# A change to a kernel

A Trainium2 kernel in raw Bass. Each change is traced through the code before it is run; then its result is given, and at the end why.

## The inputs

From the reference program:

~~~python
D_MODEL = 1024
BATCH = 1
SEQ = 256
DEPTH = 1
CHUNK = 64
CONV_W = D_MODEL // 2
CONV_K = 3
N_HEADS = 8
HEAD_DIM = 64
ATT_W = N_HEADS * HEAD_DIM
IDX_HEADS = 4
IDX_DIM = 64
IDX_TOPK = 256
IDX_SCALE = (IDX_HEADS * IDX_DIM) ** -0.5
SPLIT_SIZES = (CONV_W, CONV_W, CONV_W,
               ATT_W, ATT_W, ATT_W,
               IDX_HEADS * IDX_DIM, IDX_DIM, IDX_HEADS,
               D_MODEL, D_MODEL)
IN_W = sum(SPLIT_SIZES)
N_EXPERTS = 32
TOP_K = 4
D_FF = D_MODEL
SWIGLU_LIMIT = 7.0
SWIGLU_ALPHA = 1.702
EXPERT_BLOCK = 256
EPS = 1e-6
kernel_name = 'hybrid_conv_dsa_moe_adaln_block'
_drawn_inputs = setup_inputs
def setup_inputs(seed: int = 0) -> dict:
    key = jax.random.key(seed)
    ks = jax.random.split(key, 20)
    f32 = jnp.float32
    def dense(k, shape, fan_in):
        return jax.random.normal(k, shape, f32) * fan_in ** -0.5
    def gain(k, shape):
        return 1.0 + 0.1 * jax.random.normal(k, shape, f32)
    def bias(k, shape, s):
        return s * jax.random.normal(k, shape, f32)
    L = DEPTH
    return {
        'x': jax.random.normal(ks[0], (BATCH, SEQ, D_MODEL), f32),
        'c': jax.random.normal(ks[1], (BATCH, D_MODEL), f32),
        'w_ada': dense(ks[2], (L, D_MODEL, 6 * D_MODEL), D_MODEL),
        'b_ada': bias(ks[3], (L, 6 * D_MODEL), 0.02),
        'norm1_g': gain(ks[4], (L, D_MODEL)),
        'w_in': dense(ks[5], (L, D_MODEL, IN_W), D_MODEL),
        'conv_w': dense(ks[6], (L, CONV_K, CONV_W), CONV_K),
        'q_norm_g': gain(ks[7], (L, HEAD_DIM)),
        'k_norm_g': gain(ks[8], (L, HEAD_DIM)),
        'w_conv_out': dense(ks[9], (L, CONV_W, D_MODEL), CONV_W),
        'w_attn_out': dense(ks[10], (L, ATT_W, D_MODEL), ATT_W),
        'w_o': dense(ks[11], (L, D_MODEL, D_MODEL), D_MODEL),
        'norm2_g': gain(ks[12], (L, D_MODEL)),
        'w_router': dense(ks[13], (L, D_MODEL, N_EXPERTS), D_MODEL),
        'b_router': bias(ks[14], (L, N_EXPERTS), 0.01),
        'w_gate_up': dense(ks[15], (L, N_EXPERTS, D_MODEL, 2 * D_FF), D_MODEL),
        'b_gate_up': bias(ks[16], (L, N_EXPERTS, 2 * D_FF), 0.02),
        'w_down': dense(ks[17], (L, N_EXPERTS, D_FF, D_MODEL), D_FF),
        'b_down': bias(ks[18], (L, N_EXPERTS, D_MODEL), 0.02),
    }
def setup_inputs(seed=0):
    import zlib
    import numpy as np
    out = dict(_drawn_inputs(seed))
    spreads = {}
    factors = {'q_norm_g': 3.949, 'k_norm_g': 4.021, 'b_router': 3.2, 'b_gate_up': 8.0, 'b_down': 8.0}
    for name, (base, spread) in spreads.items():
        noise = np.random.default_rng([zlib.crc32(name.encode()), seed]).standard_normal(out[name].shape)
        drawn = base * np.exp(spread * noise) if base else spread * noise
        out[name] = __import__('jax').numpy.asarray(drawn.astype(out[name].dtype))
    for name, factor in factors.items():
        out[name] = (out[name] * factor).astype(out[name].dtype)
    return out
~~~

## The kernel

This version passes the check below. Parts that the changes do not touch are left out, as marked.

~~~python
from contextlib import ExitStack
import concourse.bass as bass
from concourse import mybir
F32 = mybir.dt.float32
BF16 = mybir.dt.bfloat16
I32 = mybir.dt.int32
U32 = mybir.dt.uint32
ALU = mybir.AluOpType
ACT = mybir.ActivationFunctionType
AX_X = mybir.AxisListType.X
P = 128
D = 1024
T = 256
NT = T // P
KC = D // P
CONV = 512
HEADS = 8
HD = 64
# ... lines 19 to 22 left out
EXPERTS = 32
ROUTE = 4
# ... lines 25 to 28 left out
EPS = 1e-6
# ... lines 30 to 32 left out
BANK = 512
# ... lines 34 to 48 left out
JOBS = (["qi", "kiwi", "q0", "q1", "k0", "k1", "v0", "v1", "xin0", "xin1", "gc0", "gc1", "mod4", "mod5", "gb0", "gb1",
         "mod6", "mod7", "ga0", "ga1", "ga2", "ga3", "mod8", "mod9", "gB0", "gB1", "gB2", "gB3", "mod10", "mod11"]
        + [f"pa{n}" for n in range(4)] + [f"pb{n}" for n in range(4)] + [f"wo{n}" for n in range(4)])
JOB = {name: i for i, name in enumerate(JOBS)}
UNITS = 2 * 4
FIRST_UNIT_JOB = JOB["xin0"]
def hybrid_block(nc, x, c, w_ada, b_ada, norm1_g, w_in, conv_w, q_norm_g, k_norm_g, w_conv_out, w_attn_out, w_o,
                 norm2_g, w_router, b_router, w_gate_up, b_gate_up, w_down, b_down, out):
    with ExitStack() as ctx:
        def sb(name, shape, dt=F32):
            return ctx.enter_context(nc.sbuf_tensor(name, shape, dt))
        def sem(name):
            return ctx.enter_context(nc.semaphore(name))
        ps = ctx.enter_context(nc.psum_tensor("ps", [P, 8, BANK], F32))
        ring = sb("ring", [P, RING, SLOT])
        xs = sb("xs", [P, NT, D])
        modacc = sb("modacc", [P, 2, D])
        featT = sb("featT", [P, 2048])
        work = sb("work", [P, 4096])
        g1_row = sb("g1_row", [P, D])
        a2_row = sb("a2_row", [P, D])
        sh2_row = sb("sh2_row", [P, D])
        g2_row = sb("g2_row", [P, D])
        prod = sb("prod", [P, BANK])
        iota = sb("iota", [P, T])
        ident = sb("ident", [P, P])
# ... lines 75 to 80 stand in the diff
        br = sb("br", [1, EXPERTS])
        vec = sb("vec", [P, 64])
        rank = sb("rank", [P, NT, EXPERTS])
        gate = sb("gate", [P, NT, EXPERTS])
        counts = sb("counts", [1, EXPERTS], I32)
# ... lines 86 to 91 left out
        v_tok = ov[:, 6144:7168].rearrange("p (i n) -> p i n", i=NT)
        yA = ov[:, 4096:5120].rearrange("p (c t) -> p c t", t=T)
        qT = ov[:, 7168:8192].rearrange("p (c t) -> p c t", t=T)
        kT = ov[:, 8192:9216].rearrange("p (c t) -> p c t", t=T)
        qiT = ov[:, 9216:9728].rearrange("p (c t) -> p c t", t=T)
        kiT = ov[:, 9728:9984]
        gains = ov[:, 9984:10112].rearrange("p (a d) -> p a d", a=2)
# ... lines 99 to 107 stand in the diff
        am = work[:, 1536:2048].rearrange("p (i s) -> p i s", i=NT)
        sq = work[:, 2048:2560]
        lg = work[:, 2048:3072].rearrange("p (b h s) -> p b h s", b=2, h=2)
        pT = work[:, 3072:4096].rearrange("p (b h s t) -> p b h s t", b=2, h=2, s=2)
        h2 = work[:, 0:2048].rearrange("p (i n) -> p i n", i=NT)
        bd = work[0:EXPERTS, 2048:3072]
        bias3 = work[0:96, 3072:4096].bitcast(BF16)
        bias_raw = modacc[0:96, :, :].rearrange("p i n -> p (i n)")
        part = [modacc[:, 0, :].bitcast(BF16).rearrange("p (i n) -> p i n", i=NT),
                modacc[:, 1, :].bitcast(BF16).rearrange("p (i n) -> p i n", i=NT),
                g1_row[:, :].bitcast(BF16).rearrange("p (i n) -> p i n", i=NT)]
        gT = prod[0:EXPERTS, 0:T]
# ... lines 120 to 133 left out
        silu_c = vec[:, 0:8]
# ... lines 135 to 138 left out
        ms = vec[:, 40:42]
        rstd = vec[:, 42:44]
# ... lines 141 to 143 left out
        hs = sb("hs", [P, 32])
        rt = sb("rt", [P, 64])
# ... lines 146 to 154 stand in the diff
        x_in = sem("x_in")
# ... lines 156 to 163 stand in the diff
        consts = sem("consts")
        dve_step = sem("dve_step")
# ... lines 166 to 175 left out
        mod_summed = sem("mod_summed")
# ... lines 177 to 179 left out
        job_done = sem("job_done")
# ... lines 181 to 201 left out
        x1_ready = sem("x1_ready")
        sumsq2 = sem("sumsq2")
        ms2_done = sem("ms2_done")
        std2_done = sem("std2_done")
        h2_ready = sem("h2_ready")
        h2_T = sem("h2_T")
        h2T_dve = sem("h2T_dve")
        h2T_act = sem("h2T_act")
        part0 = sem("part0")
        rest0 = sem("rest0")
        part1 = sem("part1")
        parts_ready = sem("parts_ready")
        router_done = sem("router_done")
        top_ready = sem("top_ready")
        top_exp = sem("top_exp")
        mask_b_ready = sem("mask_b_ready")
        gates_ready = sem("gates_ready")
        rank_done = sem("rank_done")
        gate_T = sem("gate_T")
        gT_ready = sem("gT_ready")
# ... lines 222 to 238 left out
        main_sems = (onehot_ready, sg_ready, gathered, xg_ready, gu_done, glu_ready, lin_ready, prod_ready,
# ... lines 240 to 247 left out
        GLU, LIN, AUX, YB = 4, 5, 6, 7
        MORE_PASSES = range(1, T // SLOTS)
        def slot(item):
            return ring[:, ITEM[item] % FRONT_RING, :]
# ... lines 252 to 254 left out
        def turns(eng, body):
            body(0, 0)
            with eng.Fori(0, (EXPERTS - 2) // 3) as group:
                for j in range(3):
                    body(1 + j, group)
            body(EXPERTS - 1, 0)
# ... lines 261 to 266 stand in the diff
                    if was[0] == "ada":
                        sp.wait_ge(ada_steps, KC * (was[1] + 1))
                    else:
                        sp.wait_ge(w_used, PE_ITEMS.index(was) + 1)
# ... lines 271 to 286 left out
            def load_expert(first, group):
# ... lines 288 to 306 left out
                if first == 0:
                    sp.wait_ge(merged, 4)
            turns(sp, load_expert)
            for i in range(NT):
                sp.wait_ge(fin_ready, i + 1)
                sp.dma_start(out[0, i * P:(i + 1) * P, :], xs[:, i, :]).then_inc(out_done, 16)
            sp.wait_ge(out_done, 16 * NT)
        @block.gpsimd
        def _(pool):
            pool.memset(ident[:], 0.0).then_inc(consts, 1)
# ... lines 317 to 325 stand in the diff
                               pattern=[[1, P]], channel_multiplier=-1).then_inc(consts, 1)
# ... lines 327 to 339 stand in the diff
            pool.wait_ge(gu_bias_in, 48)
            pool.wait_ge(pv_done, UNITS)
            n = 0
            for r in range(3):
                rs = slice(32 * r, 32 * r + 32)
                for step in range(r + 1):
                    if step:
                        pool.tensor_tensor(bias_raw[rs, :], bias_raw[rs, :], bias3[rs, :], ALU.subtract)\
                            .then_inc(bias_steps, 1)
                        n += 1
                        pool.wait_ge(bias_steps, n)
# ... lines 351 to 356 stand in the diff
            def step(ins):
# ... lines 358 to 372 stand in the diff
            for i in range(NT):
                act.activation(featT[:, 0:D], xs[:, i, :], ACT.Square, accum_out=ms[:, i:i + 1]).then_inc(sumsq1, 1)
                act.wait_ge(sumsq1, i + 1)
            act.wait_ge(ms1_done, 1)
            act.activation(rstd[:, :], ms[:, :], ACT.Sqrt).then_inc(std1_done, 1)
            act.wait_ge(xT_done, 1)
            act.wait_ge(mod1_ready, 1)
# ... lines 380 to 385 stand in the diff
                act.activation(dst, ps[:, 4 + j % 2, :], func, scale=scale).then_inc(bank_read[j % 2], 1)
            def fold(ap):
                return ap.rearrange("p c t -> p (c t)")
            job_copy("qi", fold(qiT))
            j = JOB["kiwi"]
            act.wait_ge(job_done, j + 1)
            step(act.activation(kiT, ps[:, 5, 0:T], ACT.Copy))
            act.activation(vec[:, 32:40], ps[:, 5, T:T + 8], ACT.Copy, scale=IDX_SCALE).then_inc(bank_read[1], 1)
# ... lines 394 to 400 left out
                                   ACT.Relu).then_inc(relu_done, 1)
            for i in range(NT):
# ... lines 403 to 412 stand in the diff
                               ACT.Copy).then_inc(qkT_ready, 1)
            def softmax_exp(u):
                i, w = u // 4, P * (u // 4 + 1)
                act.wait_ge(max_ready, u + 1)
                for h in range(2):
                    act.activation(lg[:, u % 2, h, 0:w], lg[:, u % 2, h, 0:w], ACT.Exp, bias=neg_max[:, u % 2, h:h + 1],
                                   accum_out=row_sum[:, u % 2, h:h + 1]).then_inc(exp_done, 1)
# ... lines 420 to 432 left out
            for name in JOBS[FIRST_UNIT_JOB:JOB["pa0"]]:
# ... lines 434 to 451 left out
                    probs_T_copy(k // 2)
                if k % 2 == 0 and k // 2 < UNITS:
# ... lines 454 to 474 stand in the diff
                               bias=rt[:, 24 + i:25 + i], accum_out=rt[:, 26 + i:27 + i]).then_inc(top_exp, 1)
            def evacuate_gather(sems, dst, v):
                act.wait_ge(sems[2], v)
                act.activation(dst, ps[:, AUX, :], ACT.Copy).then_inc(sems[3], 1)
# ... lines 479 to 488 left out
            def expert(first, group):
# ... lines 490 to 500 left out
                if first < EXPERTS - 1:
                    evacuate_gather(main_sems, xg, e + 2)
                evacuate_transposes(main_sems, sgT, e + 1)
# ... lines 504 to 506 left out
        def _(dve):
            n_step = [0]
            def step(ins):
                n_step[0] += 1
# ... lines 511 to 524 stand in the diff
            dve.tensor_copy(small[:, 0:28], ps[:, 7, 0:28]).then_inc(rows_out, 1)
            dve.wait_ge(sig_c_done, 1)
            dve.wait_ge(rows_out, 1)
            dve.tensor_tensor(silu_c, small[:, 0:8], sig_c, ALU.mult).then_inc(silu_done, 1)
            dve.wait_ge(silu_done, 1)
            dve.wait_ge(sumsq1, 2)
            dve.tensor_scalar(ms[:, :], ms[:, :], 1.0 / D, EPS, ALU.mult, ALU.add).then_inc(ms1_done, 1)
# ... lines 532 to 546 left out
            for i in range(NT):
# ... lines 548 to 551 left out
                for h in range(1, IDX_HEADS):
                    ins = dve.scalar_tensor_tensor(out=s, in0=relu[:, h % 2, h // 2, 0:w], scalar=wi[:, i, h:h + 1],
# ... lines 554 to 613 left out
            for name in JOBS[FIRST_UNIT_JOB:JOB["pa0"]]:
                j = JOB[name]
                n = int(name[-1])
                bank = ps[:, 4 + j % 2, :]
# ... lines 618 to 649 left out
            for n in range(4):
# ... lines 651 to 654 left out
                dve.wait_ge(job_done, j + 1)
                dve.wait_ge(bank_read[jg % 2], jg // 2 + 1)
                dve.tensor_tensor(s, ps[:, 4 + j % 2, :], s, ALU.mult).then_inc(bank_read[j % 2], 1)
# ... lines 658 to 664 stand in the diff
                dve.wait_ge(job_done, j + 1)
                if n:
                    dve.wait_ge(x1_ready, n)
# ... lines 668 to 725 stand in the diff
                ins.then_inc(sems[0], 1)
            def build_scatter(sems, e, lo):
                for i in range(NT):
                    ins = dve.tensor_scalar(sg[:, i], iota[:, lo].unsqueeze(1).broadcast_to([P, 2, SLOTS]),
                                            rank[:, i, bass.ds(e, 1)], gate[:, i, bass.ds(e, 1)], ALU.is_equal, ALU.mult)
                ins.then_inc(sems[1], 1)
            def pick_expert(e):
                dve.tensor_copy(pick_e[0:96, :], pick[:, bass.ds(e, 1)].broadcast_to([96, SLOTS])).then_inc(pick_ready, 1)
            def swiglu(sems, v):
# ... lines 735 to 743 left out
                dve.tensor_tensor(act_v, lin, sig, ALU.mult).then_inc(sems[9], 1)
            def evacuate_y(sems, bank, dst, v):
                dve.wait_ge(sems[13], v)
# ... lines 747 to 755 stand in the diff
                e = dve.snap(first + 3 * group)
                count = dve.value_load(counts[0:1, bass.ds(e, 1)])
# ... lines 758 to 761 left out
                with dve.If(count > SLOTS):
                    with dve.Fori(1, T // SLOTS) as p:
                        with dve.If(count > p * SLOTS):
# ... lines 765 to 770 left out
                            evacuate_y(more_sems, AUX, y_o, v)
                            dve.reg_add(more, more, 1)
                buffers_free()
                if first < EXPERTS - 1:
                    build_onehot(main_sems, e + 1, first_places)
                build_scatter(main_sems, e, first_places)
# ... lines 777 to 782 stand in the diff
            for i in range(NT):
                for half in range(2):
                    cols = slice(half * BANK, (half + 1) * BANK)
                    step(dve.tensor_tensor(prod[:], ps[:, 2 * i + half, :], g2_row[:, cols], ALU.mult))
                    ins = dve.tensor_tensor(xs[:, i, cols], xs[:, i, cols], prod[:], ALU.add)
# ... lines 788 to 792 left out
        def _(pe):
# ... lines 794 to 796 left out
            def feature_job(name, cols, item, src=hT, kc=KC, m=BANK):
# ... lines 798 to 801 left out
                for n, at in enumerate(cols):
                    for k in range(kc):
                        ins = pe.matmul(ps[:, 4 + j % 2, n * T:(n + 1) * T], w[:, k, at:at + P], src[:, k, :],
                                        start=(k == 0), stop=(k == kc - 1))
# ... lines 806 to 813 stand in the diff
                for i in range(NT):
                    ins = pe.transpose(ps[:, k // 2, (k % 2) * T + i * P:(k % 2) * T + (i + 1) * P],
                                       xn[:, i, k * P:(k + 1) * P], ident[:])
            ins.then_inc(xT_done, 1)
            pe.wait_ge(rows_out, 1)
# ... lines 819 to 826 stand in the diff
            used = [0]
            block_last = {"kiwi": ("in", "idx"), "q1": ("in", "q"), "k1": ("in", "k"), "v1": ("in", "v"),
# ... lines 829 to 837 left out
            def job(name):
                j = JOB[name]
                bank = ps[:, 4 + j % 2, :]
# ... lines 841 to 843 left out
                elif name == "kiwi":
# ... lines 845 to 850 left out
                    for i in range(NT):
                        for k in range(KC):
                            ins = pe.matmul(bank[:, T + 4 * i:T + 4 * i + 4], hT[:, k, i * P:(i + 1) * P],
                                            w[:, k, WI - QI:WI - QI + 4], start=(k == 0), stop=(k == KC - 1),
                                            skip_group_check=True)
# ... lines 856 to 868 left out
                    finish(feature_job(name, (2 * m * P, (2 * m + 1) * P), item=("in", f"{name[:-1]}{n // 2}")))
                elif name[:3] == "mod":
# ... lines 871 to 878 stand in the diff
                        pe.nop().then_inc(mod_summed, 1)
                elif name[:2] in ("pa", "pb"):
                    if name == "pa0":
                        pe.wait_ge(bank_read[0], JOB["gb0"] // 2 + 1)
                        pe.wait_ge(bank_read[1], JOB["gb1"] // 2 + 1)
# ... lines 884 to 887 left out
                else:
                    i, half = n // 2, n % 2
# ... lines 890 to 904 left out
            for i in range(NT):
                w = P * (i + 1)
                for h in range(IDX_HEADS):
                    half = slice(64 * (h % 2), 64 * (h % 2) + 64)
# ... lines 909 to 919 left out
            def logits(u):
# ... lines 921 to 926 left out
                for h in range(2):
                    half = slice(64 * h, 64 * h + 64)
# ... lines 929 to 941 left out
            def values(u):
# ... lines 943 to 946 left out
                if u == 0:
                    pe.wait_ge(bank_read[1], JOB["v1"] // 2 + 1)
                for h in range(2):
                    for s in range(n):
                        head = 2 * hp + h
                        ins = pe.matmul(ps[64 * h:64 * h + 64, 7, (u % 2) * P:(u % 2) * P + P],
# ... lines 953 to 959 stand in the diff
                    values(k // 2 - 1)
                if k % 2 == 1 and k // 2 < UNITS:
# ... lines 962 to 1001 stand in the diff
                    n = 0
                    for h in part:
                        for i in range(NT):
                            ins = pe.matmul(ps[:, AUX, k * SLOTS:(k + 1) * SLOTS], h[:, i, k * P:(k + 1) * P],
                                            onehot[:, i, :], start=(n == 0), stop=(n == 5))
                            n += 1
                ins.then_inc(sems[2], 1)
            def wait_sixth(first, group, q):
# ... lines 1010 to 1012 left out
            def gate_up(sems, src, first, group, main):
                for j in range(2):
                    for bank, at in ((GLU, 0), (LIN, FF)):
                        pe.matmul(ps[64 * j:64 * j + 64, bank, :], pick_e[0:96, :],
                                  bias3[:, at + j * BANK:at + (j + 1) * BANK], start=True, stop=False,
                                  skip_group_check=True)
# ... lines 1019 to 1049 left out
            def scatter(sems, src, rows_t, v, last=False):
                pe.wait_ge(sems[14], v)
                pe.wait_ge(sems[12], v)
                for i in range(NT):
                    for j in range(2):
# ... lines 1055 to 1065 stand in the diff
                e = pe.snap(first + 3 * group)
                count = pe.value_load(counts[0:1, bass.ds(e, 1)])
                def operands_ready():
# ... lines 1069 to 1072 left out
                with pe.If(count > SLOTS):
                    with pe.Fori(1, T // SLOTS) as p:
                        with pe.If(count > p * SLOTS):
# ... lines 1076 to 1079 left out
                            gate_up(more_sems, xg_o, first, group, False)
                            turn_act(more_sems, v)
                            down(more_sems, AUX, first, group, False, v)
# ... lines 1083 to 1085 left out
                gate_up(main_sems, xg, first, group, True)
                if first < EXPERTS - 1:
# ... lines 1088 to 1095 stand in the diff
            turns(pe, expert)
            scatter(main_sems, y, sgT, EXPERTS, last=True).then_inc(acc_done, 1)
_INS = ['x', 'c', 'w_ada', 'b_ada', 'norm1_g', 'w_in', 'conv_w', 'q_norm_g', 'k_norm_g', 'w_conv_out', 'w_attn_out',
        'w_o', 'norm2_g', 'w_router', 'b_router', 'w_gate_up', 'b_gate_up', 'w_down', 'b_down']
# ... lines 1100 to 1114 left out
~~~

## The check

Each version is built for the chip and then run in the instruction-level simulator with its race detector on. The run must end, and the outputs must be finite and agree with the reference within bounds. A version can fail by a data race, a semaphore race, a deadlock, NaN or inf, wrong values, a read of memory that it has not written, or a refusal by the build. The simulator fills memory that was never written with NaN and refuses most reads of bytes that still belong to an earlier tile.

## Change 1, to the kernel above

~~~diff
--- before.py
+++ after.py
@@ -75,6 +75,7 @@
         ones = sb("ones", [P, P])
         before = sb("before", [P, P], BF16)
         ones_b = sb("ones_b", [P, P], BF16)
+        zeros_b = sb("zeros_b", [1, P], BF16)
         pick = sb("pick", [96, EXPERTS])
         small = sb("small", [P, 32])
         wr = sb("wr", [P, KC, EXPERTS])
@@ -99,9 +100,10 @@
         xinS = ov[:, 10112:11136].rearrange("p (c t) -> p c t", t=T)
         conv_u = ov[:, 11136:12168].rearrange("p (c t) -> p c t", t=T + 2)
         rows = prod[0:28, 0:P]
+        ada_bias = prod[32:44, :]
         hT = featT[:, :].rearrange("p (c t) -> p c t", t=T)
         mT = hT
-        h2T = hT
+        h2T = featT[:, :].rearrange("p (i k t) -> p i k t", i=NT, k=KC)
         relu = work[:, 0:1024].rearrange("p (b h t) -> p b h t", b=2, h=2)
         yB = work[:, 0:1024].rearrange("p (c t) -> p c t", t=T)
         score = work[:, 1024:1536].rearrange("p (i s) -> p i s", i=NT)
@@ -146,9 +148,9 @@
         lr = sb("lr", [P, NT, EXPERTS])
         idx8 = sb("idx8", [P, NT, 8], U32)
         m_b = sb("m_b", [P, NT, EXPERTS], BF16)
-        hit = work[:, 0:256].rearrange("p (i k e) -> p i k e", i=NT, k=ROUTE)
-        hit_g = work[:, 256:512].rearrange("p (i k e) -> p i k e", i=NT, k=ROUTE)
-        mask = work[:, 512:576].rearrange("p (i e) -> p i e", i=NT)
+        hit = prod[:, 0:256].rearrange("p (i k e) -> p i k e", i=NT, k=ROUTE)
+        hit_g = prod[:, 0:256].rearrange("p (i k e) -> p i k e", i=NT, k=ROUTE)
+        mask = prod[:, 256:320].rearrange("p (i e) -> p i e", i=NT)
         landed = [sem(f"landed{s}") for s in range(RING)]
         w_used = sem("w_used")
         ada_steps = sem("ada_steps")
@@ -156,8 +158,6 @@
         rows_in = sem("rows_in")
         small_in = sem("small_in")
         gains_in = sem("gains_in")
-        ada_bias_in = [sem(f"ada_bias_in{i}") for i in range(2)]
-        modacc_zero = sem("modacc_zero")
         down_bias_in = sem("down_bias_in")
         gu_bias_in = sem("gu_bias_in")
         bias_steps = sem("bias_steps")
@@ -261,6 +261,11 @@
         block = ctx.enter_context(nc.Block())
         @block.sync
         def _(sp):
+            sp.dma_start(rows[0:8, :], c.rearrange("b (k p) -> (b k) p", p=P)).then_inc(rows_in, 16)
+            sp.dma_start(rows[8:16, :], norm1_g.rearrange("b (k p) -> (b k) p", p=P)).then_inc(rows_in, 16)
+            sp.dma_start(rows[16:28, :], conv_w.rearrange("b j (k p) -> (b j k) p", p=P)).then_inc(rows_in, 16)
+            sp.dma_start(ada_bias, b_ada.rearrange("b (k n) -> (b k) n", n=BANK)).then_inc(rows_in, 16)
+            sp.dma_start(xs[:], x[0].rearrange("(i p) n -> p i n", p=P)).then_inc(x_in, 16)
             for i, (kind, n) in enumerate(STREAM):
                 if i >= FRONT_RING:
                     was = STREAM[i - FRONT_RING]
@@ -317,9 +322,10 @@
             pool.memset(ones[:], 1.0).then_inc(consts, 1)
             pool.memset(ones_b[:], 1.0).then_inc(consts, 1)
             pool.memset(pick[:], 0.0).then_inc(consts, 1)
+            pool.memset(zeros_b[:], 0.0).then_inc(consts, 1)
             pool.iota(iota[:], [[1, T]], base=0, channel_multiplier=0,
                       allow_small_or_imprecise_dtypes=True).then_inc(consts, 1)
-            pool.wait_ge(consts, 5)
+            pool.wait_ge(consts, 6)
             pool.affine_select(out=ident[:], in_=ident[:], compare_op=ALU.not_equal, fill=1.0, base=0,
                                pattern=[[-1, P]], channel_multiplier=1).then_inc(consts, 1)
             pool.affine_select(out=before[:], in_=ones_b[:], compare_op=ALU.is_gt, fill=0.0, base=0,
@@ -327,13 +333,7 @@
             for r in range(3):
                 pool.affine_select(out=pick[:], in_=pick[:], compare_op=ALU.not_equal, fill=1.0, base=-32 * r,
                                    pattern=[[-1, EXPERTS]], channel_multiplier=1).then_inc(consts, 1)
-                pool.wait_ge(consts, 8 + r)
-            for p in range(6):
-                if p >= 2:
-                    pool.wait_ge(mod_summed, p - 1)
-                pool.memset(modacc[:, p % 2, :], 0.0).then_inc(modacc_zero, 1)
-                pool.wait_ge(modacc_zero, p + 1)
-                pool.dma_start(modacc[0:1, p % 2, :], b_ada[0:1, p * D:(p + 1) * D]).then_inc(ada_bias_in[p % 2], 16)
+                pool.wait_ge(consts, 9 + r)
             pool.wait_ge(mod_summed, 6)
             for r in range(3):
                 pool.dma_start(bias_raw[32 * r:32 * r + 32, :], b_gate_up[0]).then_inc(gu_bias_in, 16)
@@ -351,6 +351,15 @@
                     pool.tensor_copy(bias3[rs, :], bias_raw[rs, :]).then_inc(bias_steps, 1)
                     n += 1
                     pool.wait_ge(bias_steps, n)
+            for i in range(NT):
+                pool.wait_ge(part0, i + 1)
+                pool.wait_ge(h2_T, i + 1)
+                pool.tensor_tensor(h2[:, i, :], h2[:, i, :], part[0][:, i, :], ALU.subtract).then_inc(rest0, 1)
+                pool.wait_ge(rest0, i + 1)
+                pool.wait_ge(part1, i + 1)
+                pool.wait_ge(x1_ready, 4)
+                pool.tensor_tensor(part[2][:, i, :], h2[:, i, :], part[1][:, i, :], ALU.subtract)\
+                    .then_inc(parts_ready, 1)
         @block.scalar
         def _(act):
             n_step = [0]
@@ -358,15 +367,6 @@
                 n_step[0] += 1
                 ins.then_inc(act_step, 1)
                 act.wait_ge(act_step, n_step[0])
-            act.dma_start(xs[:], x[0].rearrange("(i p) n -> p i n", p=P)).then_inc(x_in, 16)
-            act.dma_start(rows[0:8, :], c.rearrange("b (k p) -> (b k) p", p=P)).then_inc(rows_in, 16)
-            act.dma_start(rows[8:16, :], norm1_g.rearrange("b (k p) -> (b k) p", p=P)).then_inc(rows_in, 16)
-            act.dma_start(rows[16:28, :], conv_w.rearrange("b j (k p) -> (b j k) p", p=P)).then_inc(rows_in, 16)
-            act.dma_start(wr[:], w_router[0].rearrange("(k p) e -> p k e", p=P)).then_inc(small_in, 16)
-            act.dma_start(br[:], b_router[0:1, :]).then_inc(small_in, 16)
-            act.dma_start(a2_row[:], norm2_g[0:1, :].broadcast_to([P, D])).then_inc(small_in, 16)
-            act.dma_start(gains[:, 0, :], q_norm_g[0:1, :].broadcast_to([P, HD])).then_inc(gains_in, 16)
-            act.dma_start(gains[:, 1, :], k_norm_g[0:1, :].broadcast_to([P, HD])).then_inc(gains_in, 16)
             act.wait_ge(rows_out, 1)
             act.activation(sig_c, small[:, 0:8], ACT.Sigmoid).then_inc(sig_c_done, 1)
             act.wait_ge(x_in, 16)
@@ -380,6 +380,11 @@
             for k in range(4, KC):
                 act.activation(hT[:, k, :], ps[:, k // 2, (k % 2) * T:(k % 2 + 1) * T], ACT.Identity, bias=sh1[:, k:k + 1],
                                scale=a1[:, k:k + 1]).then_inc(hT_act, 1)
+            act.dma_start(wr[:], w_router[0].rearrange("(k p) e -> p k e", p=P)).then_inc(small_in, 16)
+            act.dma_start(br[:], b_router[0:1, :]).then_inc(small_in, 16)
+            act.dma_start(a2_row[:], norm2_g[0:1, :].broadcast_to([P, D])).then_inc(small_in, 16)
+            act.dma_start(gains[:, 0, :], q_norm_g[0:1, :].broadcast_to([P, HD])).then_inc(gains_in, 16)
+            act.dma_start(gains[:, 1, :], k_norm_g[0:1, :].broadcast_to([P, HD])).then_inc(gains_in, 16)
             def job_copy(name, dst, func=ACT.Copy, scale=1.0):
                 j = JOB[name]
                 act.wait_ge(job_done, j + 1)
@@ -403,10 +408,10 @@
                 job_copy(f"q{i}", q_tok[:, i, :])
             for i in range(NT):
                 job_copy(f"k{i}", k_tok[:, i, :])
-            for i in range(NT):
-                job_copy(f"v{i}", v_tok[:, i, :])
             act.wait_ge(head_ms, 1)
             act.activation(hs[:], hs[:], ACT.Sqrt).then_inc(head_std, 1)
+            for i in range(NT):
+                job_copy(f"v{i}", v_tok[:, i, :])
             for n, dst in enumerate((qT, qT, kT, kT)):
                 act.wait_ge(qk_T, n + 1)
                 act.activation(dst[:, :, (n % 2) * P:(n % 2) * P + P], ps[:, n, :].rearrange("p (c t) -> p c t", c=4),
@@ -454,21 +459,32 @@
                     softmax_exp(k // 2)
             act.wait_ge(pv_done, UNITS)
             act.dma_start(bd, b_down[0]).then_inc(down_bias_in, 16)
-            for i in range(NT):
+            def square_sum(i):
                 act.wait_ge(x1_ready, 2 * i + 2)
-                act.activation(ps[:, 6:8, :], xs[:, i, :].rearrange("p (b n) -> p b n", b=2), ACT.Square,
-                               accum_out=ms[:, i:i + 1]).then_inc(sumsq2, 1)
-                act.wait_ge(sumsq2, i + 1)
-            act.wait_ge(ms2_done, 1)
-            act.activation(rstd[:, :], ms[:, :], ACT.Sqrt).then_inc(std2_done, 1)
-            act.wait_ge(h2_ready, 2)
-            act.wait_ge(bias_steps, 9)
-            act.activation(part[0], h2, ACT.Copy).then_inc(part0, 1)
-            act.wait_ge(h2_T, 1)
-            for b in range(2, 4):
-                act.activation(fold(h2T[:, 2 * b:2 * b + 2, :]), ps[:, b, :], ACT.Copy).then_inc(h2T_act, 1)
-            act.wait_ge(rest0, 1)
-            act.activation(part[1], h2, ACT.Copy).then_inc(part1, 1)
+                act.activation(h2[:, i, :], xs[:, i, :], ACT.Square, accum_out=ms[:, i:i + 1]).then_inc(sumsq2, 1)
+            def root(i):
+                act.wait_ge(ms2_done, i + 1)
+                act.activation(rstd[:, i:i + 1], ms[:, i:i + 1], ACT.Sqrt).then_inc(std2_done, 1)
+            def h2T_copy(i):
+                act.wait_ge(h2_T, i + 1)
+                act.wait_ge(job_done, len(JOBS))
+                act.activation(h2T[:, i, 4:8, :], ps[:, 2 * i + 1, :].rearrange("p (k t) -> p k t", k=4), ACT.Copy)\
+                   .then_inc(h2T_act, 1)
+            def split(i):
+                act.wait_ge(h2_ready, i + 1)
+                if i == 0:
+                    act.wait_ge(bias_steps, 9)
+                act.activation(part[0][:, i, :], h2[:, i, :], ACT.Copy).then_inc(part0, 1)
+                act.wait_ge(rest0, i + 1)
+                act.activation(part[1][:, i, :], h2[:, i, :], ACT.Copy).then_inc(part1, 1)
+            square_sum(0)
+            root(0)
+            split(0)
+            square_sum(1)
+            h2T_copy(0)
+            root(1)
+            h2T_copy(1)
+            split(1)
             for i in range(NT):
                 act.wait_ge(top_ready, i + 1)
                 act.activation(rt[:, 16 + 4 * i:20 + 4 * i], rt[:, 8 * i:8 * i + 4], ACT.Exp,
@@ -511,14 +527,19 @@
                 ins.then_inc(dve_step, 1)
                 dve.wait_ge(dve_step, n_step[0])
             def ada_pair(p):
-                dve.wait_ge(ada_bias_in[p % 2], 16 * (p // 2 + 1))
+                if p >= 2:
+                    dve.wait_ge(mod_summed, p - 1)
                 for b in (2 * p, 2 * p + 1):
                     wait_landed(dve, ("ada", b))
                     acc = modacc[:, p % 2, (b % 2) * BANK:(b % 2 + 1) * BANK]
                     for k in range(KC):
-                        dve.scalar_tensor_tensor(out=acc, in0=slot(("ada", b))[:, k * BANK:(k + 1) * BANK],
-                                                 scalar=silu_c[:, k:k + 1], in1=acc, op0=ALU.mult,
-                                                 op1=ALU.add).then_inc(ada_steps, 1)
+                        w = slot(("ada", b))[:, k * BANK:(k + 1) * BANK]
+                        if k == 0:
+                            ins = dve.tensor_scalar(acc, w, silu_c[:, 0:1], None, ALU.mult)
+                        else:
+                            ins = dve.scalar_tensor_tensor(out=acc, in0=w, scalar=silu_c[:, k:k + 1], in1=acc,
+                                                           op0=ALU.mult, op1=ALU.add)
+                        ins.then_inc(ada_steps, 1)
                         dve.wait_ge(ada_steps, KC * b + k + 1)
             dve.memset(conv_u[:, :, 0:2], 0.0)
             dve.wait_ge(rows_T, 1)
@@ -658,7 +679,7 @@
                 dve.wait_ge(bank_read[j % 2], j // 2 + 1)
                 dve.tensor_tensor(m, m, s, ALU.add).then_inc(merged, 1)
             dve.wait_ge(bank_read[1], JOB["mod5"] // 2 + 1)
-            for n in range(4):
+            def residual(n):
                 i, half = n // 2, n % 2
                 j = JOB[f"wo{n}"]
                 cols = slice(half * BANK, (half + 1) * BANK)
@@ -668,58 +689,50 @@
                 dve.tensor_tensor(prod[:], ps[:, 4 + j % 2, :], g1_row[:, cols], ALU.mult).then_inc(bank_read[j % 2], 1)
                 dve.wait_ge(bank_read[j % 2], j // 2 + 1)
                 dve.tensor_tensor(xs[:, i, cols], xs[:, i, cols], prod[:], ALU.add).then_inc(x1_ready, 1)
-            dve.wait_ge(sumsq2, 2)
-            dve.tensor_scalar(ms[:, :], ms[:, :], 1.0 / D, EPS, ALU.mult, ALU.add).then_inc(ms2_done, 1)
-            dve.wait_ge(std2_done, 1)
-            step(dve.reciprocal(rstd[:, :], rstd[:, :]))
-            for i in range(NT):
+            def norm2_ms(i):
+                dve.wait_ge(sumsq2, i + 1)
+                dve.tensor_scalar(ms[:, i:i + 1], ms[:, i:i + 1], 1.0 / D, EPS, ALU.mult, ALU.add).then_inc(ms2_done, 1)
+            def norm2_rows(i):
+                dve.wait_ge(std2_done, i + 1)
+                step(dve.reciprocal(rstd[:, i:i + 1], rstd[:, i:i + 1]))
                 step(dve.scalar_tensor_tensor(out=h2[:, i, :], in0=xs[:, i, :], scalar=rstd[:, i:i + 1], in1=a2_row[:],
                                               op0=ALU.mult, op1=ALU.mult))
                 dve.tensor_tensor(h2[:, i, :], h2[:, i, :], sh2_row[:], ALU.add).then_inc(h2_ready, 1)
-            dve.wait_ge(h2_T, 1)
-            for b in range(2):
-                dve.tensor_copy(h2T[:, 2 * b:2 * b + 2, :].rearrange("p c t -> p (c t)"), ps[:, b, :])\
+            def h2T_copy(i):
+                dve.wait_ge(h2_T, i + 1)
+                dve.wait_ge(job_done, len(JOBS))
+                dve.tensor_copy(h2T[:, i, 0:4, :], ps[:, 2 * i, :].rearrange("p (k t) -> p k t", k=4))\
                    .then_inc(h2T_dve, 1)
-            dve.wait_ge(part0, 1)
-            dve.wait_ge(h2_ready, 2)
-            dve.tensor_tensor(h2, h2, part[0], ALU.subtract).then_inc(rest0, 1)
-            dve.wait_ge(rest0, 1)
-            dve.wait_ge(part1, 1)
-            dve.tensor_tensor(part[2], h2, part[1], ALU.subtract).then_inc(parts_ready, 1)
-            dve.wait_ge(parts_ready, 1)
-            dve.wait_ge(consts, 10)
-            dve.wait_ge(router_done, 1)
-            step(dve.tensor_copy(lr[:], ps[:, AUX, 0:NT * EXPERTS].rearrange("p (i e) -> p i e", i=NT)))
-            for i in range(NT):
+            idxf = rt[:, 28:36].rearrange("p (i k) -> p i k", i=NT)
+            def route(i):
+                dve.wait_ge(router_done, i + 1)
+                step(dve.tensor_copy(lr[:, i, :], ps[:, AUX + i, 0:EXPERTS]))
                 step(dve.max(rt[:, 8 * i:8 * i + 8], lr[:, i, :]))
                 dve.tensor_scalar(rt[:, 24 + i:25 + i], rt[:, 8 * i:8 * i + 1], -1.0, None, ALU.mult)\
                    .then_inc(top_ready, 1)
                 step(dve.max_index(idx8[:, i, :], rt[:, 8 * i:8 * i + 8], lr[:, i, :]))
-            step(dve.tensor_copy(rt[:, 28:36].rearrange("p (i k) -> p i k", i=NT), idx8[:, :, 0:ROUTE]))
-            idxf = rt[:, 28:36].rearrange("p (i k) -> p i k", i=NT)
-            for i in range(NT):
+                step(dve.tensor_copy(idxf[:, i, :], idx8[:, i, 0:ROUTE]))
                 step(dve.tensor_tensor(hit[:, i], iota[:, 0:EXPERTS].unsqueeze(1).broadcast_to([P, ROUTE, EXPERTS]),
                                        idxf[:, i, :].unsqueeze(2).broadcast_to([P, ROUTE, EXPERTS]), ALU.is_equal))
                 step(dve.tensor_reduce(mask[:, i, :], hit[:, i].rearrange("p k e -> p e k"), AX_X, ALU.add))
-            dve.tensor_copy(m_b[:], mask).then_inc(mask_b_ready, 1)
-            dve.wait_ge(top_exp, 2)
-            step(dve.reciprocal(rt[:, 26:28], rt[:, 26:28]))
-            for i in range(NT):
-                step(dve.tensor_scalar(rt[:, 16 + 4 * i:20 + 4 * i], rt[:, 16 + 4 * i:20 + 4 * i], rt[:, 26 + i:27 + i],
-                                       None, ALU.mult))
-                step(dve.tensor_tensor(hit_g[:, i], hit[:, i],
-                                       rt[:, 16 + 4 * i:20 + 4 * i].unsqueeze(2).broadcast_to([P, ROUTE, EXPERTS]),
-                                       ALU.mult))
-                dve.tensor_reduce(gate[:, i, :], hit_g[:, i].rearrange("p k e -> p e k"), AX_X, ALU.add)\
-                   .then_inc(gates_ready, 1)
+                dve.tensor_copy(m_b[:, i, :], mask[:, i, :]).then_inc(mask_b_ready, 1)
+            dve.wait_ge(consts, 11)
+            residual(0)
+            residual(1)
+            norm2_ms(0)
+            norm2_rows(0)
+            residual(2)
+            residual(3)
+            h2T_copy(0)
+            norm2_ms(1)
+            norm2_rows(1)
+            route(0)
+            h2T_copy(1)
+            route(1)
             dve.wait_ge(rank_done, 1)
-            step(dve.scalar_tensor_tensor(out=rank[:], in0=ps[:, YB, 0:NT * EXPERTS].rearrange("p (i e) -> p i e", i=NT),
+            step(dve.scalar_tensor_tensor(out=rank[:], in0=ps[:, GLU, 0:NT * EXPERTS].rearrange("p (i e) -> p i e", i=NT),
                                           scalar=1.0, in1=mask, op0=ALU.add, op1=ALU.mult))
             step(dve.tensor_scalar(rank[:], rank[:], -1.0, None, ALU.add))
-            step(dve.tensor_copy(counts[:], ps[0:1, YB, NT * EXPERTS:(NT + 1) * EXPERTS]))
-            dve.wait_ge(gate_T, 1)
-            dve.tensor_copy(gT, ps[0:EXPERTS, AUX, 128:128 + T]).then_inc(gT_ready, 1)
-            dve.wait_ge(gates_ready, 2)
             def build_onehot(sems, e, lo):
                 for i in range(NT):
                     ins = dve.tensor_scalar(onehot[:, i, :], iota[:, lo], rank[:, i, bass.ds(e, 1)], None, ALU.is_equal)
@@ -747,9 +760,21 @@
                 dve.tensor_copy(dst, ps[:, bank, :]).then_inc(sems[14], 1)
             first_places = slice(0, SLOTS)
             build_onehot(main_sems, 0, first_places)
+            step(dve.tensor_copy(counts[:], ps[0:1, GLU, NT * EXPERTS:(NT + 1) * EXPERTS]))
             pick_expert(0)
             dve.wait_ge(pick_ready, 1)
             dve.nop().then_inc(routed, 1)
+            dve.wait_ge(top_exp, 2 * NT)
+            step(dve.reciprocal(rt[:, 26:28], rt[:, 26:28]))
+            for i in range(NT):
+                step(dve.tensor_scalar(rt[:, 16 + 4 * i:20 + 4 * i], rt[:, 16 + 4 * i:20 + 4 * i], rt[:, 26 + i:27 + i],
+                                       None, ALU.mult))
+                step(dve.tensor_tensor(hit_g[:, i], hit[:, i],
+                                       rt[:, 16 + 4 * i:20 + 4 * i].unsqueeze(2).broadcast_to([P, ROUTE, EXPERTS]),
+                                       ALU.mult))
+                dve.tensor_reduce(gate[:, i, :], hit_g[:, i].rearrange("p k e -> p e k"), AX_X, ALU.add)\
+                   .then_inc(gates_ready, 1)
+            dve.wait_ge(gates_ready, 2)
             more = dve.alloc_register("dve_more")
             dve.reg_mov(more, 0)
             def expert(first, group):
@@ -777,6 +802,9 @@
                 swiglu(main_sems, e + 1)
                 if first < EXPERTS - 1:
                     pick_expert(e + 1)
+                if not first:
+                    dve.wait_ge(gate_T, 1)
+                    dve.tensor_copy(gT, ps[0:EXPERTS, YB, 0:T]).then_inc(gT_ready, 1)
                 evacuate_y(main_sems, YB, y, e + 1)
             turns(dve, expert)
             dve.wait_ge(acc_done, 1)
@@ -806,8 +834,8 @@
                 return ins
             def finish(ins):
                 ins.then_inc(job_done, 1)
-            pe.wait_ge(consts, 6)
-            pe.wait_ge(rows_in, 48)
+            pe.wait_ge(consts, 7)
+            pe.wait_ge(rows_in, 64)
             pe.transpose(ps[:, 7, 0:28], rows, ident[0:28, 0:28]).then_inc(rows_T, 1)
             pe.wait_ge(xn_ready, 2)
             for k in range(KC):
@@ -819,8 +847,11 @@
             for p in range(2):
                 pe.wait_ge(ada_steps, 2 * KC * (p + 1))
                 for k in range(KC):
-                    ins = pe.matmul(ps[:, 7, 32 + 8 * p + k:33 + 8 * p + k], modacc[:, p, k * P:(k + 1) * P],
-                                    ones[:, 0:1], start=True, stop=True)
+                    o = ps[:, 7, 32 + 8 * p + k:33 + 8 * p + k]
+                    b = 2 * p + k // 4
+                    pe.matmul(o, modacc[:, p, k * P:(k + 1) * P], ones[:, 0:1], start=True, stop=False)
+                    ins = pe.matmul(o, ada_bias[:, (k % 4) * P:(k % 4 + 1) * P], ident[32:44, 32 + b:33 + b],
+                                    start=False, stop=True)
                 ins.then_inc(mod_summed, 1)
             pe.wait_ge(hT_dve, 4)
             pe.wait_ge(hT_act, 4)
@@ -871,8 +902,10 @@
                     b = int(name[3:])
                     wait_bank(j)
                     pe.wait_ge(ada_steps, KC * (b + 1))
-                    ins = pe.matmul(bank, ones[:], modacc[:, (b // 2) % 2, (b % 2) * BANK:(b % 2 + 1) * BANK],
-                                    start=True, stop=True)
+                    pe.matmul(bank, ones[:], modacc[:, (b // 2) % 2, (b % 2) * BANK:(b % 2 + 1) * BANK],
+                              start=True, stop=False)
+                    ins = pe.matmul(bank, ident[32:44, 32 + b:33 + b].broadcast_to([12, P]), ada_bias,
+                                    start=False, stop=True)
                     finish(ins)
                     if b % 2:
                         pe.wait_ge(job_done, j + 1)
@@ -953,7 +986,7 @@
                                         v_tok[:, s, head * HD:(head + 1) * HD], pT[:, u % 2, h, s, :],
                                         start=(s == 0), stop=(s == n - 1), skip_group_check=True)
                 ins.then_inc(pv_done, 1)
-            for name in JOBS[FIRST_UNIT_JOB:]:
+            for name in JOBS[FIRST_UNIT_JOB:JOB["wo3"]]:
                 job(name)
                 k = JOB[name] - FIRST_UNIT_JOB
                 if k >= 2 and k % 2 == 0 and k // 2 - 1 < UNITS:
@@ -962,40 +995,50 @@
                     probs_transpose(k // 2)
                 if k % 2 == 0 and k // 2 < UNITS:
                     logits(k // 2)
+            def turn_h2(i):
+                pe.wait_ge(h2_ready, i + 1)
+                for k in range(KC):
+                    ins = pe.transpose(ps[:, 2 * i + k // 4, (k % 4) * P:(k % 4 + 1) * P],
+                                       h2[:, i, k * P:(k + 1) * P], ident[:])
+                ins.then_inc(h2_T, 1)
+            def router(i):
+                pe.wait_ge(h2T_dve, i + 1)
+                pe.wait_ge(h2T_act, i + 1)
+                o = ps[:, AUX + i, 0:EXPERTS]
+                for k in range(KC):
+                    pe.matmul(o, h2T[:, i, k, :], wr[:, k, :], start=(k == 0), stop=False)
+                pe.matmul(o, ones[0:1, :], br[:], start=False, stop=True).then_inc(router_done, 1)
+            turn_h2(0)
+            job("wo3")
             pe.wait_ge(job_done, len(JOBS))
             pe.nop().then_inc(w_used, 2)
-            for i in range(NT):
-                pe.wait_ge(h2_ready, i + 1)
-                for k in range(KC):
-                    ins = pe.transpose(ps[:, k // 2, (k % 2) * T + i * P:(k % 2) * T + (i + 1) * P],
-                                       h2[:, i, k * P:(k + 1) * P], ident[:])
-            ins.then_inc(h2_T, 1)
-            pe.wait_ge(h2T_dve, 2)
-            pe.wait_ge(h2T_act, 2)
             pe.wait_ge(small_in, 48)
-            for i in range(NT):
-                o = ps[:, AUX, i * EXPERTS:(i + 1) * EXPERTS]
-                for k in range(KC):
-                    pe.matmul(o, h2T[:, k, i * P:(i + 1) * P], wr[:, k, :], start=(k == 0), stop=False)
-                ins = pe.matmul(o, ones[0:1, :], br[:], start=False, stop=True)
-            ins.then_inc(router_done, 1)
-            pe.wait_ge(consts, 10)
-            pe.wait_ge(mask_b_ready, 1)
-            pe.matmul(ps[:, YB, 0:32], before[:], m_b[:, 0, :], start=True, stop=True)
-            pe.matmul(ps[:, YB, 32:64], ones_b[:], m_b[:, 0, :], start=True, stop=False)
-            pe.matmul(ps[:, YB, 32:64], before[:], m_b[:, 1, :], start=False, stop=True)
-            pe.matmul(ps[:, YB, 64:96], ones_b[:], m_b[:, 0, :], start=True, stop=False)
-            pe.matmul(ps[:, YB, 64:96], ones_b[:], m_b[:, 1, :], start=False, stop=True).then_inc(rank_done, 1)
-            pe.wait_ge(gates_ready, 2)
-            for i in range(NT):
-                ins = pe.transpose(ps[0:EXPERTS, AUX, 128 + i * P:128 + (i + 1) * P], gate[:, i, :], ident[:])
-            ins.then_inc(gate_T, 1)
-            pe.wait_ge(gT_ready, 1)
-            pe.wait_ge(down_bias_in, 16)
+            router(0)
+            turn_h2(1)
+            router(1)
+            pe.wait_ge(consts, 11)
             for i in range(NT):
                 for half in range(2):
-                    pe.matmul(ps[:, 2 * i + half, :], gT[:, i * P:(i + 1) * P], bd[:, half * BANK:(half + 1) * BANK],
-                              start=True, stop=False, skip_group_check=True)
+                    pe.matmul(ps[:, 2 * i + half, :], zeros_b[:], ones_b[0:1, 0:1].broadcast_to([1, BANK]), start=True,
+                              stop=False, skip_group_check=True)
+            pe.wait_ge(mask_b_ready, 2)
+            pe.matmul(ps[:, GLU, 0:32], before[:], m_b[:, 0, :], start=True, stop=True)
+            pe.matmul(ps[:, GLU, 32:64], ones_b[:], m_b[:, 0, :], start=True, stop=False)
+            pe.matmul(ps[:, GLU, 32:64], before[:], m_b[:, 1, :], start=False, stop=True)
+            pe.matmul(ps[:, GLU, 64:96], ones_b[:], m_b[:, 0, :], start=True, stop=False)
+            pe.matmul(ps[:, GLU, 64:96], ones_b[:], m_b[:, 1, :], start=False, stop=True).then_inc(rank_done, 1)
+            def turn_gates():
+                pe.wait_ge(gates_ready, 2)
+                for i in range(NT):
+                    ins = pe.transpose(ps[0:EXPERTS, YB, i * P:(i + 1) * P], gate[:, i, :], ident[:])
+                ins.then_inc(gate_T, 1)
+            def down_biases():
+                pe.wait_ge(gT_ready, 1)
+                pe.wait_ge(down_bias_in, 16)
+                for i in range(NT):
+                    for half in range(2):
+                        pe.matmul(ps[:, 2 * i + half, :], gT[:, i * P:(i + 1) * P], bd[:, half * BANK:(half + 1) * BANK],
+                                  start=False, stop=False, skip_group_check=True)
             def gather(sems, v):
                 pe.wait_ge(sems[0], v)
                 for k in range(KC):
@@ -1055,11 +1098,10 @@
                         ins = pe.matmul(ps[:, 2 * i + j, :], rows_t[64 * j:64 * j + 64, i * P:(i + 1) * P],
                                         src[64 * j:64 * j + 64, :], start=False, stop=last, skip_group_check=True)
                 return ins
-            pe.wait_ge(parts_ready, 1)
-            pe.wait_ge(part1, 1)
+            pe.wait_ge(parts_ready, 2)
+            gather(main_sems, 1)
             pe.wait_ge(routed, 1)
             pe.wait_ge(bias_steps, 9)
-            gather(main_sems, 1)
             more = pe.alloc_register("pe_more")
             pe.reg_mov(more, 0)
             def expert(first, group):
@@ -1088,8 +1130,12 @@
                     gather(main_sems, e + 2)
                 if first:
                     scatter(main_sems, y, sgT, e)
+                else:
+                    turn_gates()
                 turn_act(main_sems, e + 1)
                 pe.nop().then_inc(w_used, 1)
+                if not first:
+                    down_biases()
                 down(main_sems, YB, first, group, True, e + 1)
                 pe.wait_ge(down_done, e + 1)
                 pe.nop().then_inc(w_used, 1)
~~~

### Trace

1. Hunks in order.
   - `zeros_b` is added; `ada_bias = prod[32:44, :]`; `h2T` becomes `[i, k, t]` over featT (2·8·128 = 2048).
   - `hit`, `hit_g` and `mask` move from work to prod[0:256], prod[0:256] and prod[256:320].
   - `ada_bias_in` and `modacc_zero` go.
   - SP issues rows, bias and x; `rows_in` reaches 64.
   - Pool: one more memset, consts thresholds +1, the modacc zero/bias loop removed, the h2 subtractions added.
   - ACT: the small DMAs move later, the head Sqrt goes before the v copies, and norm 2 splits per i.
   - DVE: `ada_pair` starts with a plain product; residual, norm 2 and routing split per i; gates follow `routed`; gT is copied in expert 0.
   - PE: a K=12 bias matmul joins each mod sum; h2 transposes, router, zero fill, rank in GLU, gates in YB, down biases inside expert 0.

2. consts. Five memsets and the iota give 6, ident 7, `before` 8, pick 9, 10, 11. The loop waits 9+r, PE waits 7 for ident, and PE and DVE wait 11 later. Every threshold names its producer. `zeros_b` is written before 6 and read after 11.

3. Are the rows complete? Four SP DMAs add 16 each; PE waits `rows_in` 64, the full total, so mixed completions cannot satisfy it early. `x_in` is still 16 from one DMA. Rows use partitions 0..27, the bias 32..43, so they are disjoint.

4. Ada values. For p=0, k=5: b = 1, columns 128..255, flat index 512+128 = 640 = 5·128. For p=1, k=7: b=3, columns 384..511, index 1920 = 1024+896. `ident[32:44, 32+b]` is one only on row 32+b, which is bias row b. For mod11, column 43 picks row 11 and broadcasts over 128 outputs. Both operands start at partition 32 with K=12, a legal row start; each group opens with `start=True` and closes before the next opens in its bank.

5. Can modacc be overwritten early? `ada_pair(2)` waits `mod_summed` 1, pair 0's sum; pair 3 waits 2; pair 4 waits 3, mod5's nop after `job_done`; pair 5 waits 4. `k == 0` overwrites the accumulator, so no memset is needed, and the `ada_steps` wait covers each next k.

6. Does ada_bias survive to mod11? After the row and bias loads the visible prod writers are residual, routing, gT and the final `g2_row` products. residual(0) waits for wo0, behind mod11 on PE. Other DVE stages are left out and are not counted as writers.

7. ACT's head Sqrt now precedes v0's copy. Could `head_ms` depend on that copy? PE's v0 and v1 need banks freed by k0 and k1, already copied, so the v jobs can run; xin0 needs v0's copy. The DVE lines before `head_ms` are left out; no printed cycle results.

8. residual(0), residual(1) give `x1_ready` 2. ACT then squares into work[0:1024]; its old reader, yB in the pb jobs, finished before wo1. Square 1 goes to work[1024:2048] after `x1_ready` 4. DVE's norm2_ms(i) waits `sumsq2` i+1, so the h2 rewrite follows the scratch write. It also orders residual's last xs and prod uses before norm2_rows and route, since ACT itself waited `x1_ready`. Column-wise ms and rstd do not overlap.

9. Deadlock trial.
   - h2_ready 1 lets PE transpose into banks 0 and 1, then run wo3. ACT gives part0 1; Pool waits that and `h2_T` 1 and gives rest0 1; ACT gives part1 1 and reaches square 1.
   - DVE residual(2), residual(3) need wo2 and wo3; turn_h2(0) needs only h2_ready 1, already signalled. Pool's `x1_ready` 4 follows.
   - h2T_copy(0) on both engines opens router(0). ms2_done 2, std2_done 2, h2_ready 2 follow. PE turn_h2(1) comes after router(0); DVE route(0) needs router_done 1, then h2T_copy(1) needs `h2_T` 2. ACT's copy 1 needs the same.
   - router(1), split(1), Pool's second trip and ACT's top exponentials then run. No cycle.

10. Does h2T destroy mT before wo3 reads it? Both copies have `wait_ge(job_done, len(JOBS))`, 42, which wo3 supplies. Bank 0 goes to DVE and bank 1 to ACT, while the second row block uses 2 and 3, so no bank is shared.

11. Split buffers. Pool changes h2[:, i] only after part0 i+1 (ACT's read) and h2_T i+1 (PE's read). part[0] waits `bias_steps` 9, since modacc holds bias_raw. part[2] overwrites g1_row after `x1_ready` 4, the last g1_row read. parts_ready 2 implies part1 2 through Pool, so PE's dropped part1 wait is covered. DVE's removed parts_ready wait guarded hit in work; hit now lives in prod. The onehot address is left out.

12. PSUM after routing. router(0) is in bank 6, router(1) in 7. The zero matmuls write banks 0..3 after both h2T semaphores reached 2. They set every column's bits, and `first_mm` then add semantics follow the Trainium skill's PSUM page; later biases and any overflow scatter use `start=False` and add onto zero. Rank writes bank 4 after mask_b_ready 2, behind DVE's wo2 read.

13. Moved counts: DVE reads bank 4 columns 64..95 before `routed`, and gate_up writes GLU only after PE waits `routed`. gather(1) uses bank 6, whose logits DVE read before signalling onehot.

14. Routing data. hit[i] occupies 128 columns; mask starts at 256. `hit_g` is in-place with identical element positions, harmless for an elementwise product. Each `step` waits. ACT reads rt columns of block 0 while DVE writes block 1's columns, disjoint. Gates wait top_exp 2.

15. Expert 0. PE: gate_up, gather(2), turn_gates to bank 7, turn_act, down_biases, down. DVE: swiglu, pick, gate_T wait, gT copy, then y. swiglu needs gate_up; turn_act needs swiglu; down_biases needs gT_ready. No cycle. gT overlays hit_g, whose last read precedes gates_ready 2 and so gate_T. down writes bank 7 after gT_ready. turn_act's bank and the expert buffers are left out: reuse of YB or of bd's bytes would matter, and no printed line shows either. `if not first` is true only for body(0, 0).

16. Operands: Pool touches only SBUF; the stride-zero K=1 bf16 operands have matching dtype; `zeros_b` costs 256 bytes per partition, and the total cannot be formed.

17. No printed fault appears. The riskiest new access is the late gate transpose in YB with gT over prod, closed by `pe.wait_ge(gT_ready, 1)` before down and by `gates_ready` before the transpose. The residual risk lies in unseen aliases and in the head Sqrt's move. The forecast is that it passes.

Verdict before the run: it passes the check (chance of passing: 73 in 100).

### Result

The version deadlocked.

~~~text
DeadlockException: Deadlock detected!
simulate(): machine quiescent with 51 timeline(s) still parked — deadlock:
  core 0 I-1388: parked on SemWait { wait: SyncWait { sync_type: semaphore, id: 171, ant_name: Some("top_exp"), wait_mode: sem_ge_imm, wait_value: Some(4), wait_reg: None }, receive_overhead_ns: 7 }
  core 0 I-2879: parked on SemWait { wait: SyncWait { sync_type: semaphore, id: 178, ant_name: Some("onehot_ready"), wait_mode: sem_ge_imm, wait_value: Some(2), wait_reg: None }, receive_overhead_ns: 29 }
[cut]
~~~

## Why change 1 failed

Another version passed the same check. Against the failing version:

~~~diff
--- before.py
+++ after.py
@@ -764,7 +764,7 @@
             pick_expert(0)
             dve.wait_ge(pick_ready, 1)
             dve.nop().then_inc(routed, 1)
-            dve.wait_ge(top_exp, 2 * NT)
+            dve.wait_ge(top_exp, NT)
             step(dve.reciprocal(rt[:, 26:28], rt[:, 26:28]))
             for i in range(NT):
                 step(dve.tensor_scalar(rt[:, 16 + 4 * i:20 + 4 * i], rt[:, 16 + 4 * i:20 + 4 * i], rt[:, 26 + i:27 + i],
~~~

The scalar engine's routing loop, `for i in range(NT)`, issues one exponential per token block, each ending `.then_inc(top_exp, 1)`. With `NT = T // P` = 256 / 128 = 2, `top_exp` stops at 2. Change 1 makes the vector engine execute `dve.wait_ge(top_exp, 2 * NT)`, a wait for 4, where the passing kernel had `dve.wait_ge(top_exp, 2)`. The message shows I-1388 parked on `top_exp` with `wait_value: Some(4)`.

The vector queue stops after `routed`, so it never reaches `expert` or its `build_onehot(main_sems, e + 1, first_places)`. Only the onehot for expert 0 has been signalled. The tensor engine's `gather(main_sems, e + 2)` with e = 0 waits for `onehot_ready` 2, which matches I-2879; that this is the tensor engine's gather is likely, since the message names no engine.

The rule comes from the code: a wait cannot exceed the total that all increments will ever add. The single hunk, `dve.wait_ge(top_exp, NT)`, cures this: 2 is reached only after both exponentials have completed, so both sums and all eight weights are written. A chip would be harmed too. The Trainium skill's page on debugging hangs lists unsatisfiable semaphore waits as a kernel-level cause of a hang.

The trace in hindsight. Step 14 went wrong. It states "Gates wait top_exp 2", but the added line reads `dve.wait_ge(top_exp, 2 * NT)`, which is 4. The value 2 fits the removed `dve.wait_ge(top_exp, 2)`, not the new expression.

Step 9 ends "ACT's top exponentials then run. No cycle." The exponentials do run, but their increments were not set against the waiter, and a deadlock needs no cycle when a threshold is out of reach. Step 15's "No cycle" for expert 0 assumes that the vector engine enters `expert`; it does not.

The printed code was enough: `NT = T // P`, one `.then_inc(top_exp, 1)` inside `for i in range(NT)`, and the unchanged context around it. Unlike `x1_ready` and `sumsq2`, whose counts the trace did follow, `top_exp` was never totalled. Step 17's "No printed fault appears" is therefore false, and it places the remaining risk in unseen aliases and the head Sqrt's move, neither of which is the fault. The trace named no second fault.

To carry over. When a change moves a semaphore wait and rewrites its threshold as an expression, evaluate the expression and compare it with the total of all increments that its producers can make before that wait is passed. A search for cycles alone does not find a threshold that no producer reaches.
